# A change to a kernel

A Trainium2 kernel in Tile for eight cores. Each change is traced through the code before it is run; then its result is given, and at the end why.

## The inputs

From the reference program:

~~~python
D_MODEL = 2048
BATCH = 1
SEQ = 256
DEPTH = 1
CHUNK = 64
N_MIXERS = 2
EPS = 1e-6
GLA_HEADS = 4
GLA_KEY_WIDTH = D_MODEL // 2
GLA_VAL_WIDTH = D_MODEL
GLA_DK = GLA_KEY_WIDTH // GLA_HEADS
GLA_DV = GLA_VAL_WIDTH // GLA_HEADS
GLA_GATE_RANK = 16
GLA_GATE_TEMP = 16.0
GLA_IN_WIDTH = 2 * GLA_KEY_WIDTH + 2 * GLA_VAL_WIDTH + GLA_GATE_RANK
S5_WIDTH = D_MODEL // 2
S5_GROUP = 16
S5_GROUPS = S5_WIDTH // S5_GROUP
S5_STATE = 64
S5_DT_MIN = 1e-3
S5_DT_MAX = 1e-1
S5_EIG_CLIP = -1e-4
MLP_HIDDEN = 4 * D_MODEL
kernel_name = "hybrid_gla_s5_stream_block"
~~~

The reference program's inputs, by name, type and shape, before any split over the cores:

~~~text
x: bfloat16 [1, 256, 2048]
gla_norm: bfloat16 [1, 2048]
gla_w_in: bfloat16 [1, 2048, 6160]
gla_w_gate_up: bfloat16 [1, 16, 1024]
gla_b_gate: bfloat16 [1, 1024]
gla_o_norm: bfloat16 [1, 512]
gla_w_out: bfloat16 [1, 2048, 2048]
s5_norm: bfloat16 [0, 2048]
s5_w_in: bfloat16 [0, 2048, 1024]
s5_lam_re: bfloat16 [0, 64, 64]
s5_lam_im: bfloat16 [0, 64, 64]
s5_log_dt: bfloat16 [0, 64]
s5_b_re: bfloat16 [0, 64, 64, 16]
s5_b_im: bfloat16 [0, 64, 64, 16]
s5_c_re: bfloat16 [0, 64, 16, 64]
s5_c_im: bfloat16 [0, 64, 16, 64]
s5_d: bfloat16 [0, 1024]
s5_w_out: bfloat16 [0, 1024, 4096]
mlp_norm: bfloat16 [1, 2048]
mlp_w_up: bfloat16 [1, 2048, 8192]
mlp_w_down: bfloat16 [1, 8192, 2048]
final_norm: bfloat16 [2048]
~~~

## The kernel

This version passes the check below.

~~~python
import concourse.bass as bass
from concourse import mybir
BF = mybir.dt.bfloat16
F32 = mybir.dt.float32
AF = mybir.ActivationFunctionType
ALU = mybir.AluOpType
ET = mybir.EngineType
EIGHT = ("core_a", "core_b", "hbm")
HEAD = ("core_a", "core_b")
EPS = 1e-6
LN16 = 2.772588722239781
D = 2048
NP = 4
W = 256 // NP
def input_shard_spec():
    return {
        "gla_w_gate_up": (None, None, HEAD),
        "gla_b_gate": (None, HEAD),
        "gla_o_norm": (None, "hbm"),
        "gla_w_out": (None, None, EIGHT),
        "mlp_norm": (None, EIGHT),
        "mlp_w_up": (None, None, EIGHT),
        "mlp_w_down": (None, EIGHT, None),
        "final_norm": (EIGHT,),
    }
def kernel(tc, ins, outs):
    nc = tc.nc
    G = [list(range(8))]
    PE, V, A, P, SP = nc.tensor, nc.vector, nc.scalar, nc.gpsimd, nc.sync
    with tc.sbuf_pool(name="sb", bufs=1) as sb, tc.psum_pool(name="ps", bufs=8) as ps:
        def tile(shape, dt, name, bufs=None):
            if bufs is None:
                return sb.tile(shape, dt, name=name)
            return sb.tile(shape, dt, name=name, tag=name.rstrip("0123456789_"), bufs=bufs)
        def bank(name):
            return ps.tile([128, 512], F32, name=name, tag="bank")
        def behind(inst, gate):
            if gate is not None:
                tc.add_manual_dep(
                    inst.ins, gate.ins.name,
                    mybir.DependencyInfo(mybir.DependencyClass.Sync, mybir.DependencyReason.DATA), reason="gate",
                )
        every_z = [tile([128, 8, 129], F32, f"every_z{t}") for t in range(2)]
        every_h = [tile([128, 8, 129], F32, f"every_h{t}") for t in range(2)]
        recv = [[tile([128, 8, W], BF, f"recv{t}_{n}") for n in range(NP)] for t in range(2)]
        every_k = [tile([128, 8, 132], F32, f"every_k{t}") for t in range(2)]
        every_fa = [tile([128, 8, 96], F32, f"every_fa{t}") for t in range(2)]
        every_fb = [tile([128, 8, 36], F32, f"every_fb{t}") for t in range(2)]
        flat = every_k + every_z + every_h + every_fa + every_fb + recv[0] + recv[1]
        with tc.collective(
            replica_groups=G, shared_outs=[x[:] for x in flat], sems=10 + 2 * NP
        ) as cc, tc.manual_schedule():
            sems = list(cc.sems)
            def gather(dst, src, pattern):
                s = sems.pop()
                inc = cc.remote_dma_broadcast_einops(dst[:], src, remote_sem=s, repeat=pattern)
                cc.wait_inc(s, inc, acquire=[dst[:]])
            def scatter(dst, src, pattern):
                s = sems.pop()
                inc = cc.remote_dma_broadcast_einops(dst[:], src, remote_sem=s, rearrange=pattern)
                cc.wait_inc(s, inc, acquire=[dst[:]])
            x_sb = [tile([128, D], BF, f"big{t}", 2) for t in range(2)]
            ws = tile([128, 16, 256], BF, "ws")
            wg = tile([128, 16, 16], BF, "wg")
            wv = tile([128, 16, 256], BF, "wv")
            wr = tile([128, 16, 256], BF, "wr")
            wo = tile([128, 16, 256], BF, "wo")
            wu = tile([128, 16, 1024], BF, "wu")
            wd = tile([128, 8, 2048], BF, "wd")
            gvec = tile([16, 128], BF, "gvec")
            vecs = tile([4, 128], BF, "vecs")
            wgu = tile([17, 256], BF, "wgu")
            fin = tile([128, 256], BF, "fin")
            x = ins["x"]
            A.dma_start(out=gvec[:], in_=ins["gla_norm"][0, :].rearrange("(k p) -> k p", p=128))
            A.preload_act_table_set("natural_log_exp_and_others")
            A.dma_start(out=wgu[0:16, :], in_=ins["gla_w_gate_up"][0])
            A.dma_start(out=wgu[16:17, :], in_=ins["gla_b_gate"][:, :])
            A.dma_start(out=vecs[0:2, :], in_=ins["mlp_norm"][0, :].rearrange("(k p) -> k p", p=128))
            A.dma_start(out=vecs[2:4, :], in_=ins["gla_o_norm"][0, :].rearrange("(k p) -> k p", p=128))
            for i in range(2):
                cs = slice(1024 * i, 1024 * i + 1024)
                SP.dma_start(out=x_sb[0][:, cs], in_=x[0, 0:128, cs])
            win = ins["gla_w_in"][0].rearrange("(k p) c -> p k c", p=128)
            SP.dma_start(out=wg[:], in_=win[:, :, 6144:6160])
            SP.dma_start(out=x_sb[1][:], in_=x[0, 128:256, :])
            pid = SP.partition_id()
            soff = SP.snap((pid // 2) * 256 + ((pid % 2) * (-1024) + 1024))
            voff = SP.snap(pid * 256)
            def load_win(w, off):
                for i in range(2):
                    ks = slice(8 * i, 8 * i + 8)
                    SP.dma_start(out=w[:, ks, :], in_=win[:, ks, bass.ds(off, 256)])
            load_win(ws, soff)
            load_win(wv, voff + 2048)
            load_win(wr, voff + 4096)
            wov = ins["gla_w_out"][0].rearrange("(k p) c -> p k c", p=128)
            def load_wo(i, gate=None):
                ks = slice(8 * i, 8 * i + 8)
                behind(SP.dma_start(out=wo[:, ks, :], in_=wov[:, ks, :]), gate)
            wuv = ins["mlp_w_up"][0].rearrange("(k p) c -> p k c", p=128)
            wdv = ins["mlp_w_down"][0].rearrange("(k p) c -> p k c", p=128)
            def load_wu(c, i, gate=None):
                ks, cs = slice(8 * i, 8 * i + 8), slice(c * 256, c * 256 + 256)
                behind(SP.dma_start(out=wu[:, ks, cs], in_=wuv[:, ks, cs]), gate)
            def load_wd(m, gate=None):
                behind(SP.dma_start(out=wd[:, m, :], in_=wdv[:, m, :]), gate)
            ident = tile([128, 128], BF, "ident")
            ones = tile([128, 512], BF, "ones")
            suf = tile([128, 128], BF, "suf")
            ind = tile([128, 2], BF, "ind")
            eps = tile([128, 1], F32, "eps")
            V.memset(ones[:], 1.0)
            pv = V.partition_id()
            pair = V.snap((pv // 2) * 2)
            odd = V.snap(pv % 2)
            col = V.snap(pv * 256)
            V.memset(eps[:], EPS)
            P.affine_select(out=ident[:], in_=ones[:, 0:128], pattern=[[-1, 128]], compare_op=ALU.is_equal, fill=0.0, base=0, channel_multiplier=1)
            P.affine_select(out=suf[:], in_=ones[:, 0:128], pattern=[[-1, 128]], compare_op=ALU.is_gt, fill=0.0, base=0, channel_multiplier=1)
            P.memset(suf[64:128, 0:64], 0.0)
            P.memset(ind[:], 0.0)
            P.memset(ind[0:64, 0:1], 1.0)
            P.memset(ind[64:128, 1:2], 1.0)
            table = tile([128, 2, 2], F32, "table")
            P.memset(table[:, 0, 0:1], 1.0 / 16.0)
            P.memset(table[:, 0, 1:2], 0.0)
            P.memset(table[:, 1, 0:1], 0.0)
            P.memset(table[:, 1, 1:2], -LN16)
            sel = tile([128, 1, 2], F32, "sel")
            V.tensor_copy(sel[:], table[:, bass.ds(odd, 1), :])
            nh = [0]
            def heat(n):
                nh[0] += 1
                b = bank(f"heat{nh[0]}")
                for i in range(n):
                    PE.matmul(b[:], lhsT=ones[:, 0:128], rhs=ones[:], start=True, stop=True)
            heat(4)
            def rstd(out, ms, power=-0.5, scale=1.0, name="r"):
                l = tile([128, out.shape[1]], F32, f"ln_{name}")
                A.activation(l[:], ms, AF.Ln, bias=eps[:], scale=scale)
                return A.activation(out, l[:], AF.Exp, scale=power)
            def columns(src, n, name):
                b = bank(f"{name}p")
                bb = b[:].bitcast(BF)
                PE.transpose(bb[:, 0:n], src[:], ident[0:n, 0:n])
                o = tile([128, n], F32, name)
                V.tensor_copy(o[:], bb[:, 0:n])
                return o
            gcol = columns(gvec, 16, "gcol")
            xT = [tile([128, 16, 128], BF, f"xT{t}") for t in range(2)]
            rs1, bc = [None] * 2, [None] * 2
            tbs = {}
            def turn(t, hh):
                tb = bank(f"tp{t}{hh}")
                tbv = tb[:].bitcast(BF).rearrange("p (k q) -> p k q", k=8)
                for k in range(8):
                    kk = hh * 8 + k
                    PE.transpose(tbv[:, k, :], x_sb[t][:, kk * 128 : kk * 128 + 128], ident[:])
                tbs[t, hh] = tbv
            def evac(t, a, b):
                hh, n = a // 8, b - a
                V.tensor_tensor(
                    xT[t][:, a:b, :], tbs[t, hh][:, a - 8 * hh : b - 8 * hh, :],
                    gcol[:, a:b].unsqueeze(2).to_broadcast([128, n, 128]), ALU.mult,
                )
            msx = [tile([128, 2], F32, f"msx{t}") for t in range(2)]
            def square(t, i):
                junk = tile([128, 1024], BF, f"junk{t}{i}", 1)
                A.activation(junk[:], x_sb[t][:, 1024 * i : 1024 * i + 1024], AF.Square, scale=float(D) ** -0.5, accum_out=msx[t][:, i : i + 1])
            def stat(t):
                ms = tile([128, 1], F32, f"ms{t}")
                P.tensor_tensor(ms[:], msx[t][:, 0:1], msx[t][:, 1:2], ALU.add)
                rs1[t] = tile([128, 1], F32, f"rs1_{t}")
                rstd(rs1[t][:], ms[:], name=f"x{t}")
            def rows(t):
                hi = tile([128, 128], BF, f"dh{t}")
                lo = tile([128, 128], BF, f"dl{t}")
                V.tensor_scalar(hi[:], ident[:], rs1[t][:], None, ALU.mult)
                V.scalar_tensor_tensor(lo[:], ident[:], rs1[t][:], hi[:], ALU.mult, ALU.subtract)
                b = bank(f"bc{t}")
                PE.matmul(b[:, 0:128], lhsT=ones[:, 0:128], rhs=hi[:], start=True, stop=False)
                PE.matmul(b[:, 0:128], lhsT=ones[:, 0:128], rhs=lo[:], start=False, stop=True)
                bc[t] = tile([128, 128], F32, f"bc{t}")
                A.activation(bc[t][:], b[:, 0:128], AF.Copy)
            def proj(t, w, n, name, b=None, ks=range(16)):
                b = b or bank(name)
                for k in ks:
                    PE.matmul(b[:, 0:n], lhsT=xT[t][:, k, :], rhs=w[:, k, :], start=(k == 0), stop=(k == 15))
                return b
            def projT(t, w, b, j):
                bv = b[:, j * 128 : j * 128 + 128]
                for k in range(16):
                    PE.matmul(bv, lhsT=w[:, k, j * 128 : j * 128 + 128], rhs=xT[t][:, k, :], start=(k == 0), stop=(k == 15))
                return bv
            vS, sT, la = [None] * 2, [None] * 2, [None] * 2
            msgk = [tile([128, 132], F32, f"msgk{t}") for t in range(2)]
            mine, qT, dec, fac = [None] * 2, [None] * 2, [None] * 2, [None] * 2
            def gates1(t):
                b = proj(t, wg, 16, f"pg{t}")
                gl = tile([128, 16], BF, f"gl{t}")
                A.activation(gl[:], b[:, 0:16], AF.Copy, scale=rs1[t][:])
                return gl
            def gates2(t, gl):
                tb = bank(f"glT{t}")
                tbb = tb[:].bitcast(BF)
                PE.transpose(tbb[0:16, 0:128], gl[:], ident[:])
                glT = tile([17, 128], BF, f"glTs{t}")
                P.memset(glT[:], 1.0)
                V.tensor_copy(glT[0:16, :], tbb[0:16, 0:128])
                return glT
            us = {}
            def gates3a(t, glT):
                u = bank(f"u{t}")
                PE.matmul(u[:, 0:256], lhsT=glT[:], rhs=wgu[:], start=True, stop=True)
                us[t] = u
            def gates3b(t):
                u = us[t]
                e = tile([128, 256], F32, f"e{t}")
                A.activation(e[:], u[:, 0:256], AF.Abs)
                A.activation(e[:], e[:], AF.Exp, scale=-1.0)
                A.activation(e[:], e[:], AF.Ln, bias=1.0)
                la[t] = tile([128, 256], BF, f"la{t}")
                V.scalar_tensor_tensor(la[t][:], u[:, 0:256], 0.0, e[:], ALU.min, ALU.subtract)
            def gates4(t):
                s = bank(f"s{t}")
                PE.matmul(s[:, 0:256], lhsT=suf[:], rhs=la[t][:], start=True, stop=True)
                for j in range(2):
                    PE.matmul(s[:, 256 + 2 * j : 258 + 2 * j], lhsT=la[t][:, j * 128 : j * 128 + 128], rhs=ind[:], start=True, stop=True)
                fac[t] = tile([128, 256], F32, f"fac{t}")
                A.activation(fac[t][:], s[:, 0:256], AF.Exp, scale=sel[:, 0, 0:1], bias=sel[:, 0, 1:2])
                A.activation(msgk[t][:, 128:132], s[:, 256:260], AF.Exp, scale=1.0 / 16.0)
            def send_k(t, b):
                last = V.scalar_tensor_tensor(msgk[t][:, 0:128].bitcast(BF), b[:, 0:256], rs1[t][:], fac[t][:], ALU.mult, ALU.mult)
                gather(every_k[t], msgk[t][:], "R p f -> S p R f")
                return last
            def fetch(t):
                mine[t] = tile([128, 2, 256], BF, f"mine{t}")
                V.tensor_copy(mine[t][:], every_k[t][:].bitcast(BF)[:, bass.ds(pair, 2), 0:256])
                dec[t] = tile([128, 1, 4], F32, f"dec{t}")
                V.tensor_copy(dec[t][:], every_k[t][:, bass.ds(pair, 1), 128:132])
                tb = bank(f"qT{t}")
                tbv = tb[:].bitcast(BF)[:, 0:256].rearrange("p (j q) -> p j q", j=2)
                for j in range(2):
                    PE.transpose(tbv[:, j, :], mine[t][:, 1, j * 128 : j * 128 + 128], ident[:])
                qT[t] = tile([128, 2, 128], BF, f"qT{t}")
                A.activation(qT[t][:], tbv, AF.Copy)
            def values(t, b):
                vS[t] = tile([128, 256], BF, f"v{t}")
                A.activation(vS[t][:], b[:, 0:256], AF.Copy, scale=rs1[t][:])
            sh, se = {}, {}
            def silu1(t, bv, j):
                h = tile([128, 128], F32, f"sh{t}{j}")
                e = tile([128, 128], F32, f"se{t}{j}")
                V.tensor_tensor(h[:], bv, bc[t][:], ALU.mult)
                V.tensor_scalar(e[:], h[:], -40.0, None, ALU.max)
                A.activation(e[:], e[:], AF.Exp, scale=-1.0)
                A.activation(e[:], e[:], AF.Ln, bias=1.0)
                A.activation(e[:], e[:], AF.Exp, scale=-1.0)
                sh[t, j], se[t, j] = h, e
            def silu2(t, j):
                if j == 0:
                    sT[t] = tile([128, 2, 128], F32, f"sT{t}")
                V.scalar_tensor_tensor(sT[t][:, j, :], sh[t, j][:], vcol[:, 2 + j : 3 + j], se[t, j][:], ALU.mult, ALU.mult)
            state = [None]
            states = {}
            msgz = [None] * 2
            pbs = {}
            def outer(t):
                for c in range(2):
                    rws = slice(64 * c, 64 * c + 64)
                    pb = bank(f"pb{t}{c}")
                    for j in range(2):
                        PE.matmul(pb[:, j * 256 : j * 256 + 256], lhsT=mine[t][rws, 0, j * 128 : j * 128 + 128], rhs=vS[t][rws, :], start=True, stop=True)
                    pbs[t, c] = pb
            def accumulate(t):
                for c in range(2):
                    pb = pbs[t, c]
                    S = tile([128, 2, 256], BF, f"S{t}{c}")
                    for j in range(2):
                        if state[0] is None:
                            V.tensor_copy(S[:, j, :], pb[:, j * 256 : j * 256 + 256])
                        else:
                            V.scalar_tensor_tensor(
                                S[:, j, :], state[0][:, j, :], dec[t][:, 0, 2 * j + c : 2 * j + c + 1],
                                pb[:, j * 256 : j * 256 + 256], ALU.mult, ALU.add,
                            )
                    state[0] = S
                    states[t, c] = S
            def gla(t):
                oT = bank(f"oT{t}")
                oTv = oT[:, 0:256].rearrange("p (j q) -> p j q", j=2)
                for c in range(2):
                    rws = slice(64 * c, 64 * c + 64)
                    for jj in range(2):
                        for j in range(2):
                            PE.matmul(
                                oTv[:, jj, rws], lhsT=states[t, c][:, j, jj * 128 : jj * 128 + 128], rhs=qT[t][:, j, rws],
                                start=(j == 0), stop=(j == 1),
                            )
                msgz[t] = tile([128, 129], F32, f"msgz{t}")
                o2 = tile([128, 2, 128], BF, f"o2{t}")
                A.activation(o2[:], oTv, AF.Square)
                sp = bank(f"sp{t}")
                for j in range(2):
                    PE.matmul(sp[:, 0:1], lhsT=o2[:, j, :], rhs=ones[:, 0:1], start=(j == 0), stop=(j == 1))
                A.activation(msgz[t][:, 128:129], sp[:, 0:1], AF.Copy)
                return oTv
            def send_z(t, oTv):
                for j in range(2):
                    last = V.tensor_tensor(msgz[t][:, j * 64 : j * 64 + 64].bitcast(BF), oTv[:, j, :], sT[t][:, j, :], ALU.mult)
                gather(every_z[t], msgz[t][:], "R p f -> S p R f")
                return last
            h1 = [None] * 2
            hb = [None] * 2
            msgh = [None] * 2
            def wout(t):
                ez = every_z[t][:].bitcast(BF)
                szv = every_z[t][:, :, 128:129].rearrange("p (h two) o -> p h (two o)", two=2)
                ssh = tile([128, 4], F32, f"ssh{t}")
                V.tensor_tensor(ssh[:], szv[:, :, 0], szv[:, :, 1], ALU.add)
                rh = tile([128, 4], F32, f"rh{t}")
                rstd(rh[:], ssh[:], scale=1.0 / 512.0, name=f"z{t}")
                acc = tile([128, 256], F32, f"h1_{t}")
                hb[t] = tile([128, 256], BF, f"hb{t}")
                msgh[t] = tile([128, 129], F32, f"msgh{t}")
                for h in range(4):
                    b = bank(f"wo{t}{h}")
                    for k in range(4):
                        r, j = 2 * h + k // 2, k % 2
                        PE.matmul(
                            b[:, 0:256], lhsT=ez[:, r, j * 128 : j * 128 + 128], rhs=wo[:, r * 2 + j, :],
                            start=(k == 0), stop=(k == 3),
                        )
                    if h == 3:
                        V.scalar_tensor_tensor(hb[t][:], b[:, 0:256], rh[:, h : h + 1], acc[:], ALU.mult, ALU.add)
                        h1[t] = tile([128, 256], F32, f"h1f_{t}")
                        V.scalar_tensor_tensor(h1[t][:], b[:, 0:256], rh[:, h : h + 1], acc[:], ALU.mult, ALU.add)
                    else:
                        V.scalar_tensor_tensor(
                            acc[:], b[:, 0:256], rh[:, h : h + 1],
                            x_sb[t][:, bass.ds(col, 256)] if h == 0 else acc[:], ALU.mult, ALU.add,
                        )
                j1 = tile([128, 256], BF, f"jj{t}", 1)
                A.activation(j1[:], hb[t][:], AF.Square, scale=float(D) ** -0.5, accum_out=msgh[t][:, 128:129])
            def send_h(t):
                tb = bank(f"hT{t}")
                tbv = tb[:].bitcast(BF)[:, 0:256].rearrange("p (j q) -> p j q", j=2)
                for j in range(2):
                    PE.transpose(tbv[:, j, :], hb[t][:, j * 128 : j * 128 + 128], ident[:])
                V.tensor_scalar(msgh[t][:, 0:64].bitcast(BF), tbv[:, 0, :], vcol[:, 0:1], None, ALU.mult)
                last = A.activation(msgh[t][:, 64:128].bitcast(BF), tbv[:, 1, :], AF.Copy, scale=vcol[:, 1:2])
                gather(every_h[t], msgh[t][:], "R p f -> S p R f")
                return last
            aT = tile([128, 8, 256], BF, "aT")
            rsq = [None] * 2
            def up_scale(t):
                ss = tile([128, 1], F32, f"ss2_{t}")
                V.reduce_sum(ss[:], every_h[t][:, :, 128], axis=mybir.AxisListType.X)
                r = tile([128, 1], F32, f"rsq{t}")
                rstd(r[:], ss[:], power=-1.0, name=f"h{t}")
                rsq[t] = r
            def up(t, ms):
                eh = every_h[t][:].bitcast(BF)
                for m in ms:
                    b = bank(f"up{t}{m}")
                    for k in range(16):
                        PE.matmul(
                            b[:, 0:128], lhsT=wu[:, k, m * 128 : m * 128 + 128],
                            rhs=eh[:, k // 2, (k % 2) * 128 : (k % 2) * 128 + 128], start=(k == 0), stop=(k == 15),
                        )
                    rl = tile([128, 128], F32, f"rl{t}{m}", 4)
                    A.activation(rl[:], b[:, 0:128], AF.Relu)
                    V.tensor_tensor(aT[:, m, t * 128 : t * 128 + 128], b[:, 0:128], rl[:], ALU.mult)
            wdv4 = wd[:].rearrange("p m (s n c) -> p m s n c", s=8, n=NP)
            def down_mm(t, b, n, m):
                PE.matmul(
                    b[:].rearrange("p (s c) -> p s c", s=8), lhsT=aT[:, m, t * 128 : t * 128 + 128],
                    rhs=wdv4[:, m, :, n, :], start=(m == 0), stop=(m == 7),
                )
            def down_send(t, b, n):
                y = tile([128, 8 * W], BF, f"y{t}{n}", 5)
                A.activation(y[:, 0 : 4 * W], b[:, 0 : 4 * W], AF.Copy, scale=rsq[t][:])
                V.tensor_scalar(y[:, 4 * W :], b[:, 4 * W :], rsq[t][:], None, ALU.mult)
                scatter(recv[t][n], y[:], "R p (S c) -> S p R c")
            msgfa = [tile([128, 96], F32, f"msgfa{t}") for t in range(2)]
            msgfb = [tile([128, 36], F32, f"msgfb{t}") for t in range(2)]
            h2 = [tile([128, 256], F32, f"h2_{t}") for t in range(2)]
            def piece(t, n, s):
                cs = slice(n * W, n * W + W)
                V.tensor_tensor(h2[t][:, cs], s, h1[t][:, cs], ALU.add)
                j2 = tile([128, W], BF, f"jk{t}{n}", 2)
                A.activation(j2[:], h2[t][:, cs], AF.Square, scale=float(D) ** -0.5, accum_out=msgfb[t][:, 32 + n : 33 + n])
                dst = msgfa[t][:, 32 * n : 32 * n + 32] if n < 3 else msgfb[t][:, 0:32]
                V.tensor_tensor(dst.bitcast(BF), h2[t][:, cs], fin[:, cs], ALU.mult)
                if n == 2:
                    gather(every_fa[t], msgfa[t][:], "R p f -> S p R f")
                if n == 3:
                    gather(every_fb[t], msgfb[t][:], "R p f -> S p R f")
            def sum_pe(t, n):
                b = bank(f"fs{t}{n}")
                for r in range(8):
                    PE.matmul(b[:, 0:W], lhsT=ident[:], rhs=recv[t][n][:, r, :], start=(r == 0), stop=(r == 7))
                piece(t, n, b[:, 0:W])
            def sum_v(t, n):
                s = tile([128, W], F32, f"rs{t}{n}", 2)
                V.reduce_sum(s[:], recv[t][n][:].rearrange("p r c -> p c r"), axis=mybir.AxisListType.X)
                piece(t, n, s[:])
            def last(t):
                tot = tile([128, 1], F32, f"tot{t}")
                V.reduce_sum(tot[:], every_fb[t][:, :, 32:36], axis=mybir.AxisListType.XY)
                r = tile([128, 1], F32, f"rs3_{t}")
                rstd(r[:], tot[:], name=f"f{t}")
                o = tile([128, D], BF, f"big{2 + t}", 2)[:].rearrange("p (r f) -> p r f", r=8)
                ea = every_fa[t][:].bitcast(BF)
                eb = every_fb[t][:].bitcast(BF)
                for i in range(4):
                    rr = slice(2 * i, 2 * i + 2)
                    if i % 2 == 0:
                        V.tensor_scalar(o[:, rr, 0:192], ea[:, rr, :], r[:], None, ALU.mult)
                        V.tensor_scalar(o[:, rr, 192:256], eb[:, rr, 0:64], r[:], None, ALU.mult)
                    else:
                        A.activation(o[:, rr, 0:192], ea[:, rr, :], AF.Copy, scale=r[:])
                        A.activation(o[:, rr, 192:256], eb[:, rr, 0:64], AF.Copy, scale=r[:])
                    SP.dma_start(
                        out=outs[0][0, t * 128 : t * 128 + 128, 512 * i : 512 * i + 512].rearrange("p (r f) -> p r f", r=2),
                        in_=o[:, rr, :],
                    )
            def front(t, rb):
                silu1(t, projT(t, wr, rb, 0), 0)
                fetch(t)
                outer(t)
                accumulate(t)
                silu2(t, 0)
                silu1(t, projT(t, wr, rb, 1), 1)
                o = gla(t)
                silu2(t, 1)
                return send_z(t, o)
            square(0, 0)
            turn(0, 0)
            evac(0, 0, 8)
            square(0, 1)
            turn(0, 1)
            stat(0)
            evac(0, 8, 16)
            heat(2)
            gl0 = gates1(0)
            turn(1, 0)
            glT0 = gates2(0, gl0)
            turn(1, 1)
            square(1, 0)
            gates3a(0, glT0)
            evac(1, 0, 8)
            evac(1, 8, 12)
            gates3b(0)
            b0 = proj(0, ws, 256, "ps0", None, range(8))
            square(1, 1)
            gates4(0)
            proj(0, ws, 256, "ps0", b0, range(8, 16))
            evac(1, 12, 16)
            k0 = send_k(0, b0)
            load_wo(0, k0)
            stat(1)
            gl1 = gates1(1)
            b1 = proj(1, ws, 256, "ps1", None, range(8))
            rows(0)
            glT1 = gates2(1, gl1)
            proj(1, ws, 256, "ps1", b1, range(8, 16))
            gates3a(1, glT1)
            gates3b(1)
            vcol = columns(vecs, 4, "vcol")
            v0 = proj(0, wv, 256, "pv0")
            values(0, v0)
            gates4(1)
            k1 = send_k(1, b1)
            load_wo(1, k1)
            z0 = front(0, bank("pr0"))
            load_wu(0, 0, z0)
            values(1, proj(1, wv, 256, "pv1"))
            rows(1)
            z1 = front(1, bank("pr1"))
            wout(0)
            hh0 = send_h(0)
            load_wu(0, 1, z1)
            wout(1)
            load_wu(1, 0, hh0)
            up_scale(0)
            up(0, (0,))
            hh1 = send_h(1)
            load_wu(1, 1, hh1)
            for c in range(2, 4):
                for i in range(2):
                    load_wu(c, i)
            SP.dma_start(out=fin[:], in_=ins["final_norm"][:].partition_broadcast(128))
            for m in range(8):
                load_wd(m)
            up(0, (1, 2, 3))
            up_scale(1)
            up(1, (0, 1))
            up(0, (4, 5))
            up(1, (2, 3))
            up(0, (6, 7))
            up(1, (4, 5, 6, 7))
            bs = [bank(f"dn0{n}") for n in range(NP)]
            for m in range(8):
                for n in range(NP):
                    down_mm(0, bs[n], n, m)
            for n in range(NP):
                down_send(0, bs[n], n)
            for n in range(NP):
                b = bank(f"dn1{n}")
                for m in range(8):
                    down_mm(1, b, n, m)
                down_send(1, b, n)
                if n == 0:
                    sum_v(0, 0)
                    sum_v(0, 1)
                if n == 1:
                    sum_v(0, 2)
                    sum_v(0, 3)
                    sum_pe(1, 0)
                if n == 2:
                    last(0)
                    sum_pe(1, 1)
            for n in range(2, 4):
                sum_pe(1, n)
            last(1)
~~~

## The check

Each version is built for the chip and then run in the instruction-level simulator with its race detector on. The run must end, and the outputs must be finite and agree with the reference within bounds. A version can fail by a data race, a semaphore race, a deadlock, NaN or inf, wrong values, a read of memory that it has not written, or a refusal by the build. The simulator fills memory that was never written with NaN and refuses most reads of bytes that still belong to an earlier tile. Tile gives a tile its slot at its first write; tiles of one tag take their slots in the order in which the code first writes them, while other ready work may be reordered; a deadlock over slots is found when the kernel is built.

## Change 1, to the kernel above

~~~diff
--- before.py
+++ after.py
@@ -1,5 +1,7 @@
 import concourse.bass as bass
 from concourse import mybir
+from concourse.kernels.custom_comms.operand import DstId, remote_transfer
+from concourse.replica_groups import PhysicalAddress, get_dma_mask_from_physical, logical_to_physical_core_id
 BF = mybir.dt.bfloat16
 F32 = mybir.dt.float32
 AF = mybir.ActivationFunctionType
@@ -43,10 +45,10 @@
         every_z = [tile([128, 8, 129], F32, f"every_z{t}") for t in range(2)]
         every_h = [tile([128, 8, 129], F32, f"every_h{t}") for t in range(2)]
         recv = [[tile([128, 8, W], BF, f"recv{t}_{n}") for n in range(NP)] for t in range(2)]
-        every_k = [tile([128, 8, 132], F32, f"every_k{t}") for t in range(2)]
+        peer = [tile([128, 256], BF, f"peer{t}") for t in range(2)]
         every_fa = [tile([128, 8, 96], F32, f"every_fa{t}") for t in range(2)]
         every_fb = [tile([128, 8, 36], F32, f"every_fb{t}") for t in range(2)]
-        flat = every_k + every_z + every_h + every_fa + every_fb + recv[0] + recv[1]
+        flat = peer + every_z + every_h + every_fa + every_fb + recv[0] + recv[1]
         with tc.collective(
             replica_groups=G, shared_outs=[x[:] for x in flat], sems=10 + 2 * NP
         ) as cc, tc.manual_schedule():
@@ -112,8 +114,8 @@
             eps = tile([128, 1], F32, "eps")
             V.memset(ones[:], 1.0)
             pv = V.partition_id()
-            pair = V.snap((pv // 2) * 2)
             odd = V.snap(pv % 2)
+            even = V.snap(1 - pv % 2)
             col = V.snap(pv * 256)
             V.memset(eps[:], EPS)
             P.affine_select(out=ident[:], in_=ones[:, 0:128], pattern=[[-1, 128]], compare_op=ALU.is_equal, fill=0.0, base=0, channel_multiplier=1)
@@ -170,7 +172,7 @@
                 A.activation(junk[:], x_sb[t][:, 1024 * i : 1024 * i + 1024], AF.Square, scale=float(D) ** -0.5, accum_out=msx[t][:, i : i + 1])
             def stat(t):
                 ms = tile([128, 1], F32, f"ms{t}")
-                P.tensor_tensor(ms[:], msx[t][:, 0:1], msx[t][:, 1:2], ALU.add)
+                (V if t else P).tensor_tensor(ms[:], msx[t][:, 0:1], msx[t][:, 1:2], ALU.add)
                 rs1[t] = tile([128, 1], F32, f"rs1_{t}")
                 rstd(rs1[t][:], ms[:], name=f"x{t}")
             def rows(t):
@@ -194,8 +196,12 @@
                     PE.matmul(bv, lhsT=w[:, k, j * 128 : j * 128 + 128], rhs=xT[t][:, k, :], start=(k == 0), stop=(k == 15))
                 return bv
             vS, sT, la = [None] * 2, [None] * 2, [None] * 2
-            msgk = [tile([128, 132], F32, f"msgk{t}") for t in range(2)]
-            mine, qT, dec, fac = [None] * 2, [None] * 2, [None] * 2, [None] * 2
+            msgk = [tile([128, 256], BF, f"msgk{t}") for t in range(2)]
+            pair_cols = [tile([128, 2, 256], BF, f"pair{t}") for t in range(2)]
+            qT, dec, fac = [None] * 2, [None] * 2, [None] * 2
+            glTs = [tile([17, 128], BF, f"glTs{t}") for t in range(2)]
+            for t in range(2):
+                P.memset(glTs[t][:], 1.0)
             def gates1(t):
                 b = proj(t, wg, 16, f"pg{t}")
                 gl = tile([128, 16], BF, f"gl{t}")
@@ -205,8 +211,7 @@
                 tb = bank(f"glT{t}")
                 tbb = tb[:].bitcast(BF)
                 PE.transpose(tbb[0:16, 0:128], gl[:], ident[:])
-                glT = tile([17, 128], BF, f"glTs{t}")
-                P.memset(glT[:], 1.0)
+                glT = glTs[t]
                 V.tensor_copy(glT[0:16, :], tbb[0:16, 0:128])
                 return glT
             us = {}
@@ -229,20 +234,35 @@
                     PE.matmul(s[:, 256 + 2 * j : 258 + 2 * j], lhsT=la[t][:, j * 128 : j * 128 + 128], rhs=ind[:], start=True, stop=True)
                 fac[t] = tile([128, 256], F32, f"fac{t}")
                 A.activation(fac[t][:], s[:, 0:256], AF.Exp, scale=sel[:, 0, 0:1], bias=sel[:, 0, 1:2])
-                A.activation(msgk[t][:, 128:132], s[:, 256:260], AF.Exp, scale=1.0 / 16.0)
+                dec[t] = tile([128, 4], F32, f"dec{t}")
+                A.activation(dec[t][:], s[:, 256:260], AF.Exp, scale=1.0 / 16.0)
             def send_k(t, b):
-                last = V.scalar_tensor_tensor(msgk[t][:, 0:128].bitcast(BF), b[:, 0:256], rs1[t][:], fac[t][:], ALU.mult, ALU.mult)
-                gather(every_k[t], msgk[t][:], "R p f -> S p R f")
+                last = V.scalar_tensor_tensor(msgk[t][:], b[:, 0:256], rs1[t][:], fac[t][:], ALU.mult, ALU.mult)
+                V.tensor_copy(pair_cols[t][:, bass.ds(odd, 1), :], msgk[t][:].unsqueeze(1))
                 return last
+            def swap():
+                sem = [sems.pop(), sems.pop()]
+                for arm in tc.SwitchCoreId([ET.Pool], n=128):
+                    here = arm.pa.phys
+                    there = logical_to_physical_core_id(arm.logical ^ 1, arm.node_id_4, trn_type="TRN2")
+                    pa = PhysicalAddress.from_phys(there)
+                    mask = get_dma_mask_from_physical(here, there)
+                    engines = [e for e in range(16) if mask >> e & 1][:8]
+                    for t in range(2):
+                        cc.remote_dma_fused([
+                            remote_transfer(
+                                dst_ids=[DstId(rid=pa.rid, pnc=pa.pnc)], dma_engine_mask=sum(1 << e for e in engines),
+                                remote_sem=sem[t].sem, src=msgk[t][:], dst=peer[t][:],
+                            )
+                        ])
+                for t in range(2):
+                    cc.wait_inc(sem[t], 8, acquire=[peer[t][:]])
             def fetch(t):
-                mine[t] = tile([128, 2, 256], BF, f"mine{t}")
-                V.tensor_copy(mine[t][:], every_k[t][:].bitcast(BF)[:, bass.ds(pair, 2), 0:256])
-                dec[t] = tile([128, 1, 4], F32, f"dec{t}")
-                V.tensor_copy(dec[t][:], every_k[t][:, bass.ds(pair, 1), 128:132])
+                V.tensor_copy(pair_cols[t][:, bass.ds(even, 1), :], peer[t][:].unsqueeze(1))
                 tb = bank(f"qT{t}")
                 tbv = tb[:].bitcast(BF)[:, 0:256].rearrange("p (j q) -> p j q", j=2)
                 for j in range(2):
-                    PE.transpose(tbv[:, j, :], mine[t][:, 1, j * 128 : j * 128 + 128], ident[:])
+                    PE.transpose(tbv[:, j, :], pair_cols[t][:, 1, j * 128 : j * 128 + 128], ident[:])
                 qT[t] = tile([128, 2, 128], BF, f"qT{t}")
                 A.activation(qT[t][:], tbv, AF.Copy)
             def values(t, b):
@@ -271,7 +291,7 @@
                     rws = slice(64 * c, 64 * c + 64)
                     pb = bank(f"pb{t}{c}")
                     for j in range(2):
-                        PE.matmul(pb[:, j * 256 : j * 256 + 256], lhsT=mine[t][rws, 0, j * 128 : j * 128 + 128], rhs=vS[t][rws, :], start=True, stop=True)
+                        PE.matmul(pb[:, j * 256 : j * 256 + 256], lhsT=pair_cols[t][rws, 0, j * 128 : j * 128 + 128], rhs=vS[t][rws, :], start=True, stop=True)
                     pbs[t, c] = pb
             def accumulate(t):
                 for c in range(2):
@@ -282,7 +302,7 @@
                             V.tensor_copy(S[:, j, :], pb[:, j * 256 : j * 256 + 256])
                         else:
                             V.scalar_tensor_tensor(
-                                S[:, j, :], state[0][:, j, :], dec[t][:, 0, 2 * j + c : 2 * j + c + 1],
+                                S[:, j, :], state[0][:, j, :], dec[t][:, 2 * j + c : 2 * j + c + 1],
                                 pb[:, j * 256 : j * 256 + 256], ALU.mult, ALU.add,
                             )
                     state[0] = S
@@ -428,9 +448,6 @@
                     )
             def front(t, rb):
                 silu1(t, projT(t, wr, rb, 0), 0)
-                fetch(t)
-                outer(t)
-                accumulate(t)
                 silu2(t, 0)
                 silu1(t, projT(t, wr, rb, 1), 1)
                 o = gla(t)
@@ -458,43 +475,58 @@
             gates4(0)
             proj(0, ws, 256, "ps0", b0, range(8, 16))
             evac(1, 12, 16)
-            k0 = send_k(0, b0)
-            load_wo(0, k0)
             stat(1)
             gl1 = gates1(1)
+            send_k(0, b0)
             b1 = proj(1, ws, 256, "ps1", None, range(8))
-            rows(0)
             glT1 = gates2(1, gl1)
             proj(1, ws, 256, "ps1", b1, range(8, 16))
             gates3a(1, glT1)
             gates3b(1)
+            rows(0)
+            v0 = proj(0, wv, 256, "pv0", None, range(8))
+            gates4(1)
+            proj(0, wv, 256, "pv0", v0, range(8, 16))
+            k1 = send_k(1, b1)
+            swap()
+            load_wo(0)
+            load_wo(1)
+            values(0, v0)
+            fetch(0)
+            outer(0)
+            accumulate(0)
             vcol = columns(vecs, 4, "vcol")
-            v0 = proj(0, wv, 256, "pv0")
-            values(0, v0)
-            gates4(1)
-            k1 = send_k(1, b1)
-            load_wo(1, k1)
             z0 = front(0, bank("pr0"))
             load_wu(0, 0, z0)
             values(1, proj(1, wv, 256, "pv1"))
             rows(1)
-            z1 = front(1, bank("pr1"))
+            fetch(1)
+            outer(1)
+            accumulate(1)
+            rb = bank("pr1")
+            silu1(1, projT(1, wr, rb, 0), 0)
+            silu2(1, 0)
             wout(0)
+            silu1(1, projT(1, wr, rb, 1), 1)
             hh0 = send_h(0)
-            load_wu(0, 1, z1)
+            o1 = gla(1)
+            silu2(1, 1)
+            z1 = send_z(1, o1)
+            load_wu(0, 1, z0)
+            load_wu(1, 0, hh0)
+            load_wu(1, 1)
+            up_scale(0)
+            up(0, (0, 1))
             wout(1)
-            load_wu(1, 0, hh0)
-            up_scale(0)
-            up(0, (0,))
+            up(0, (2,))
             hh1 = send_h(1)
-            load_wu(1, 1, hh1)
+            up(0, (3,))
             for c in range(2, 4):
                 for i in range(2):
-                    load_wu(c, i)
+                    load_wu(c, i, hh1)
             SP.dma_start(out=fin[:], in_=ins["final_norm"][:].partition_broadcast(128))
             for m in range(8):
                 load_wd(m)
-            up(0, (1, 2, 3))
             up_scale(1)
             up(1, (0, 1))
             up(0, (4, 5))
~~~

### Trace

1. Hunks in order.
- Imports: `DstId, remote_transfer, PhysicalAddress, get_dma_mask_from_physical, logical_to_physical_core_id`.
- `every_k` ([128,8,132] F32) becomes `peer` ([128,256] BF), also in `flat`.
- `pair` register removed, `even = V.snap(1 - pv % 2)` added.
- `stat(1)` adds on V, `stat(0)` on P.
- `msgk` becomes BF [128,256]; `pair_cols` [128,2,256] replaces `mine`; the `glTs` tiles and memsets are hoisted.
- `gates4` writes a local `dec[t]` [128,4].
- `send_k` copies into `pair_cols`; new `swap`; `fetch` fills the other slot.
- `outer` takes the new name, and `accumulate` drops the middle index of `dec[t]`.
- `front` loses fetch, outer and accumulate; the main order and load gates change.

2. Names. Is any removed name still read? `every_k` and `pair` occurred only in `flat`, the gather and `fetch`, all rewritten. `mine` was read in `fetch` and `outer`, both now on `pair_cols`. `k0` is gone, and `load_wo(0)` passes None, which `behind` accepts. `voff`, `soff` and `col` are untouched. Nothing dangles.

3. Slot contents. `soff` is `(pid // 2) * 256 + ((pid % 2) * (-1024) + 1024)`: core 0 loads columns 1024.., the key half; core 1 loads 0.., the query half. Core 0: odd=0, own key goes to slot 0, even=1 takes the peer's query. Core 1: odd=1, own query to slot 1, even=0 takes the peer's key. `outer` reads slot 0 (key) and `fetch` transposes slot 1 (query). Before, `bass.ds(pair, 2)` gave even core then odd core, the same layout. Core 7 writes slot 1 and receives core 6's key into slot 0. Both slots are full before PE reads; the shapes [128,1,256] agree with `unsqueeze(1)`.

4. Decay. It formerly came from the even core of the pair. Is the local value the same? `gla_w_gate_up` and `gla_b_gate` are sharded by HEAD = (core_a, core_b), so the two hbm partners share gate columns. `la` does not use `sel`; only `fac` does. The decay `Exp` has scale 1/16 on both cores. So `dec` is equal, and `dec[t][:, 2j+c : 2j+c+1]` matches columns 256+2j+c. `gates4(1)` precedes `accumulate(1)`.

5. Swap semaphores. The collective gives `10 + 2 * NP` = 18. Uses: swap 2, z 2, h 2, fa 2, fb 2, recv 8: 18. Every core pops in one program order, so partners name the same semaphore. Each sem gets increments from one sender, for one transfer. The mask keeps eight engines, `[:8]`, and the wait asks 8. The Trainium skill's DMA page has each participating engine post +1 after its data lands, so 8 would mean that all data landed. How `remote_dma_fused` counts is not printed, nor is the width of the mask returned by `get_dma_mask_from_physical`; fewer than eight bits would leave the wait short. This is the residual risk.

6. Could `peer[t]` be overwritten while read, or `msgk[t]` change under the send? Each is a bufs=1 tile with a unique name, written once per run: `msgk[0]` by `send_k(0)`, `msgk[1]` by `send_k(1)`, both before `swap()`. `peer` is read only in `fetch`, behind `acquire=[peer[t][:]]`. `peer` is in `shared_outs`, as `every_k` was. No second write exists.

7. Can the cores wait in a circle? Each core sends both tiles, then waits; the data sent needs only local work from before `swap`. The z gather of tile 0 needs `front(0)`; the h gather of tile 0 now comes before z of tile 1, on every core alike, and `send_h(0)` needs only `wout(0)`, hence z0. `wout(1)` follows `send_z(1, o1)`. No core needs a later message to make an earlier one.

8. PSUM, eight banks, first-write order: heat1, gcolp, tp00, tp01, heat2, pg0, tp10, glT0, tp11, u0, ps0, s0, pg1, ps1, glT1, u1, bc0, pv0, s1, qT0, pb00, pb01, vcolp, pr0, oT0, sp0, pv1, bc1, qT1, pb10, pb11, pr1, wo00..wo03, hT0, oT1, sp1, up00. Take the tightest points and, at each, the tile eight places back. At s1 (19), ps0 (11) is read by `send_k(0)`, written earlier. At pb01 (22), ps1 (14) is read by `send_k(1)`, earlier. At sp0 (26), pv0 is read by `values(0, v0)`, earlier. At wo00 (33), oT0 is freed by `send_z(0)`, earlier. At up00 (40), the last read of pr1 (32) is `silu1(1, projT(1, wr, rb, 1), 1)`, before `up`. pr1 stays live across `wout(0)` with four wo banks: five of eight. No cycle.

9. Engine order of the first part: V runs evac(1,12,16), the stat add, then `send_k(0)`; the latter wants `fac[0]`, which A makes before the `Ln` of `stat(1)`. A waits for V's stat add, which does not wait on later A work. `rows(0)` now follows `gates3b(1)`, and `bc[0]` is ready before `silu1(0,...)`. The acyclic order holds.

10. Moved reads. `vcol` is made before `front(0)`, whose `silu2` reads it. `glTs` is memset to 1.0 before V overwrites rows 0 to 15, leaving row 16 for the bias. `accumulate(0)` comes before `gla(0)`, `accumulate(1)` before `gla(1)`, and `rows(1)` before `silu1(1,...)`. `outer(1)` follows `values(1,...)`.

11. Weights. `up(0, (0, 1))` reads columns 0 to 255, c=0, both halves issued earlier behind z0. `up(0, (2,))` and `(3,)` read c=1, loaded behind hh0 and ungated. c=2 and 3 wait for hh1, produced before `up(0, (3,))`; their first reader is `up(0, (4, 5))`. SP waits on hh1 for them, and nothing before hh1 needs those blocks. `load_wo` precedes `wout(0)`.

12. Legality and space. V's `stat(1)` reads two SBUF columns at the same partition start. The Pool memsets are in SBUF. `send_k` has one PSUM tensor input. Space shrinks: two 4224-byte `every_k` go, two 512-byte `peer` come, and `pair_cols` equals `mine`.

13. No fault was found in the printed lines. The riskiest new access is `fetch`'s read of `peer`, closed by `cc.wait_inc(sem[t], 8, acquire=[peer[t][:]])` if eight engines post one increment each. What remains is the unseen fused-transfer call, whose failure would show first as a hang or a build refusal. A pass is forecast.

Verdict before the run: it passes the check (chance of passing: 77 in 100).

### Result

The version passed the check.

## Why change 1 passed

A near version read memory that it had not written, or went out of bounds:

~~~text
concourse.bass_interp.WorkerFailure: Worker process crashed during simulation: 1 (exit code 1), 2 (exit code 1), 3 (exit code 1), 4 (exit code 1), 5 (exit code 1), 6 (exit code 1), 7 (exit code 1), 8 (exit code 1)
Worker 1 raised RuntimeError: Attempt to read data for sbuf tensor wu_130 (id: 31) accessed memory that's uninitialized
(The other workers' errors are in this exception's `raised`, and on stderr.)
~~~

From that version to this one:

~~~diff
--- before.py
+++ after.py
@@ -515,4 +515,5 @@
             load_wu(0, 1, z0)
             load_wu(1, 0, hh0)
+            load_wu(1, 1)
             up_scale(0)
             up(0, (0, 1))
@@ -521,5 +522,4 @@
             hh1 = send_h(1)
             up(0, (3,))
-            load_wu(1, 1, z1)
             for c in range(2, 4):
                 for i in range(2):
~~~

The place that could most easily break is `wu`, since the change reorders its loads and its readers together. `up(0, (2,))` reads `wu[:, k, m * 128 : m * 128 + 128]` with m = 2, columns 256 to 383, for k = 0 to 15. `load_wu(c, i)` writes k = 8i to 8i+7 and columns 256c to 256c+255. Columns 256 to 511 therefore need both `load_wu(1, 0, hh0)` and `load_wu(1, 1)`, and here both stand before `up(0, (0, 1))`.

In the near version the second load, `load_wu(1, 1, z1)`, stood after `up(0, (3,))`. Its run stopped with "sbuf tensor wu_130 (id: 31) accessed memory that's uninitialized". The message names the tensor, not the instruction. Likely it is the k = 8 matmul of `up(0, (2,))`, the first read of k = 8 to 15 in those columns. The lines that differ only move that load and drop its gate.

The deciding rule comes from the code order and the message: a read that precedes, in the code, the only write of its bytes has no earlier write to wait for. The other new access, `fetch`'s read of `peer`, holds through `acquire=[peer[t][:]]`. `wait_inc` itself holds no engine; the later read of `peer` waits for the count.

On a chip. No chip run of this version is shown, and a pass in the simulator leaves that open.

The trace in hindsight. The forecast was right. Step 11 decided it: it found that `up(0, (2,))` and `up(0, (3,))` read c=1 and that its blocks are loaded earlier "behind hh0 and ungated", which is the ordering the near version lacked. One step is false: step 7 says "Each core sends both tiles, then waits". `cc.wait_inc` executes nothing there; the `V.tensor_copy` in `fetch`, which reads `peer`, waits. The step's conclusion stands. The 18 semaphores, the bank positions (`s1` 19, `pr1` 32, `up00` 40) and the 4224 and 512 bytes recount correctly. Step 5's doubt rested on the unprinted `remote_dma_fused` and mask helper; the pass settles, in the simulator only, that a count of 8 is met.

To carry over. When weight loads and the matmuls that read them are reordered, list for each reader the k range and columns it covers, and check that every load block under that range stands before it in the code.
